# A change to a kernel

A Trainium2 kernel in raw Bass. Each change is traced through the code before it is run; then its result is given, and at the end why.

## The inputs

From the reference program:

~~~python
D_MODEL = 1024
BATCH = 1
SEQ = 256
DEPTH = 2
CHUNK = 64
PE_DIM = 256
EPS = 1e-6
M_HEADS = 4
M_DK = 256
M_DV = 256
M_QK = M_HEADS * M_DK
M_V = M_HEADS * M_DV
CONV_K = 4
R_HEADS = 4
R_DK = 256
R_DV = 512
R_QK = R_HEADS * R_DK
R_V = R_HEADS * R_DV
ROPE_BASE = 10000.0
D_FF = 4 * D_MODEL
IN_SIZES = (M_QK, M_QK, M_V, M_V, M_HEADS, M_HEADS, R_QK, R_QK, R_V, R_V, D_MODEL, D_MODEL)
N_IN = M_QK * 2 + M_V * 2 + M_HEADS * 2 + R_QK * 2 + R_V * 2 + D_MODEL * 2
F_GATE_OFFSET = M_QK * 2 + M_V * 2 + M_HEADS
GLA_HEADS = 4
GLA_VW = D_MODEL // 2
GLA_DV = GLA_VW // GLA_HEADS
GLA_KW = GLA_VW // 2
GLA_DK = GLA_KW // GLA_HEADS
GLA_LORA = 16
GLA_TAU = 16.0
GLA_CHUNK = 64
RWKV_W = D_MODEL - GLA_VW
RWKV_HEAD = 64
RWKV_HEADS = RWKV_W // RWKV_HEAD
RWKV_W_LORA = 32
RWKV_A_LORA = 32
RWKV_G_LORA = 96
RWKV_LNX_EPS = 64e-5
ATT_HEADS = 8
ATT_HEAD = D_MODEL // ATT_HEADS
IDX_HEADS = 8
IDX_DIM = 64
TOPK_MAX = 256
Q_BLOCK = 128
ROPE_THETA = 10000.0
NEG = -1e30
def setup_inputs(seed=0):
    out = dict(first_inputs(seed))
    for name, value in second_inputs(seed + 1).items():
        if name != "x":
            out[name + "_2"] = value
    return out
def setup_inputs(seed=0):
    import zlib
    import numpy as np
    out = dict(_drawn_inputs(seed))
    spreads = {}
    factors = {'conv_b': 5.812,
     'norm3_g': 3.933,
     'gla_a_b_2': 4.439,
     'gla_norm_g_2': 4.668,
     'rwkv_w2_2': 8.0,
     'rwkv_a0_2': 3.334,
     'rwkv_lnx_g_2': 2.856,
     'rwkv_lnx_b_2': 5.013}
    for name, (base, spread) in spreads.items():
        noise = np.random.default_rng([zlib.crc32(name.encode()), seed]).standard_normal(out[name].shape)
        drawn = base * np.exp(spread * noise) if base else spread * noise
        out[name] = __import__('jax').numpy.asarray(drawn.astype(out[name].dtype))
    for name, factor in factors.items():
        out[name] = (out[name] * factor).astype(out[name].dtype)
    return out
~~~

## The kernel

This version passes the check below. Parts that the changes do not touch are left out, as marked.

~~~python
from contextlib import ExitStack
import numpy as np
import concourse.bass as bass
from concourse import mybir
F32 = mybir.dt.float32
F32R = mybir.dt.float32r
U32 = mybir.dt.uint32
BF16 = mybir.dt.bfloat16
ALU = mybir.AluOpType
ACT = mybir.ActivationFunctionType
AXX = mybir.AxisListType.X
P = 128
# ... lines 13 to 15 left out
KD = D // P
# ... lines 17 to 39 left out
assert CHUNKS_A % 2 == 0 and TILES_A % RAW == 0
# ... lines 41 to 61 left out
assert LAYERS * ROWS_USED % RROW == 0
# ... lines 63 to 80 left out
CHUNK_T = 64
# ... lines 82 to 91 left out
CONST_EVEN = CONST_B["iota"][0]
CONST_LEAD = CONST_B["cos128"][0]
SMALL = 64
LEAD = 496
EVEN, EVEN_OUT, ODD, ODD_OUT = 0, 12, 148, 156
PEER_Q, PEER_UV = (16, 160), (20, 164)
TILES_B = 292
ALPHA = (2 * LAYERS) ** 0.25
LN_EPS, LNX_EPS = 1e-5, 64e-5
GH, GDK, GDV = 4, 64, 128
RH, RN = 8, 64
EW = 512
AH, AD = 8, 128
IH, ID = 8, 64
SELECT = 64
KEYS, PH, PK = 128, 8, 16
JH = KEYS // 2
PAIRS = JH // 2
GT = 4
HOT = 3
PARTS, HOT_PARTS = 3, 2
DENSE = 192
SPARSE = S - DENSE
GROUPS = DENSE // GT
SLOTS = PH * PK // 2
EXPERT_PAIRS = 2 * PAIRS
SETS = 16
SET_PAIRS = EXPERT_PAIRS // SETS
SET_J = 2 * SET_PAIRS
GATE_BANKS = (6, 7, 1, 2, 3)
# ... lines 122 to 130 stand in the diff
_g = 0
for _p in range(FIRST_GATED, LAST_GATED + 1):
    _units = (9,) if (_p - FIRST_GATED) % 2 else (5, UNITS - 1)
    GROUPS_IN[_p] = [(_u, _g + _i) for _i, _u in enumerate(_units)]
    _g += len(_units)
assert _g == GROUPS
# ... lines 137 to 150 stand in the diff
    return [g for u, g in GROUPS_IN.get(p, ()) if u == UNITS - 1]
def tile_of(q):
    n = q % EXPERT_PAIRS
    return n + PAIRS * (n // PAIRS) + PAIRS * (q // EXPERT_PAIRS)
ECOL = {}
_c = 0
for _name, _n in (("mu_side", 2), ("mu", 12), ("gla_a_b", 2), ("w0", 4), ("a0", 4), ("k_k", 4), ("k_a", 4), ("r_k", 4)):
    ECOL[_name] = _c
    _c += _n
ECOLS = _c
ORDER_B = [("gqk", EVEN, 1, "act"), ("gv", EVEN + 2, 1, "act"), ("gg", EVEN + 4, 1, "act"), ("r", EVEN + 6, 1, "act"),
           ("k", EVEN + 8, 1, "act"), ("v", EVEN + 10, 1, "act"), ("eout", EVEN_OUT, 2, "dve"), ("pq0", PEER_Q[0], 2, "act"),
           ("oqi", ODD, 1, "dve"), ("okv", ODD + 2, 1, "dve"), ("oq", ODD + 4, 2, "dve"), ("oout", ODD_OUT, 2, "dve"),
           ("pq1", PEER_Q[1], 2, "act")]
CHUNK_B, TILE_B, READ_B = {}, {}, []
for _name, _t, _n, _by in ORDER_B:
    for _i in range(_n):
        CHUNK_B[_name, _i] = len(READ_B)
        TILE_B[_name, _i] = _t + 2 * _i
        READ_B.append((_by, 1 + sum(b == _by for b, _ in READ_B)))
LO_BY_POOL = set(range(2, 25))
LO_COUNT = {}
_counts = {True: 0, False: LAYERS * TILES_A}
for _t in range(TILES_B):
    _by = _t in (EVEN_OUT, EVEN_OUT + 1) or any(_t - _first in LO_BY_POOL for _first in PEER_UV)
    _counts[_by] += 1
    LO_COUNT[_t] = (_by, _counts[_by])
LORA = 1024
G2, W2 = (slice(0, 96), slice(0, EW)), (slice(96, 128), slice(0, EW))
GA2, A2 = (slice(0, 32), slice(EW, EW + 256)), (slice(32, 64), slice(EW, 2 * EW))
EROW = {"gla_g": slice(0, GDV), "lnx_g": slice(GDV, GDV + EW), "lnx_b": slice(GDV + EW, GDV + 2 * EW)}
EROWS = GDV + 2 * EW
HALVES = tuple(slice(t * P, (t + 1) * P) for t in range(TT))
FT = EW // P
GP = GH // 2
CH = P // CHUNK_T
A_LAYER = {"conv_done": 8, "decay_ready": 4, "ff_hi": 8, "ff_lo": 8, "floor_ready": 1, "fm_ready": 1, "gate_mm": 6, "gate_held": 1,
           "gated": 14, "gi_ready": 1, "gw_split": 2, "gz_ready": 1, "half_done": 3, "hstd_ready": 2, "lf_ready": 1,
           "lnf_ready": 1, "m_ready": 1, "merged_ready": 2, "mmask_ready": 4, "pe_mm": 3, "pe_held": 2, "read_act": 16, "read_dve": 28,
           "rqk_ready": 4, "ry_read": 4, "score_done": 8, "sq_ready": 8, "stats_ready": 2, "std_ready": 6, "n_hi": 24, "n_lo": 24, "t_hi": 16,
           "t_lo": 16, "tap_ready": 8, "trans_done": 28, "weighed_ready": 8, "xn_ready": 12, "y_done": 8, "y_ready": 6}
def steps(*names):
    return {name: i + 1 for i, name in enumerate(names)}
EVEN_PE = steps("side", "la", "w", "a", "g", "scores", "keys", "kv", "o")
EVEN_ACT = steps("side", "gates", "lnexp", "w", "decays", "a", "keys", "squares", "kk", "copied", "std")
EVEN_DVE = steps("side", "la", "cumsum", "decayed", "scores", "states", "gla")
CHUNKS = TT * CH
LEVEL_STEPS = [f"{s}{n}" for n in range(LEVELS) for s in "xd"]
RW_PE = steps("sums", "norm", "nat", "lr", *LEVEL_STEPS[2:], "z", "y")
RW_ACT = steps("decays", "norm", "nat", "z", "std")
RW_DVE = steps("cumsum", "bonus", "norm", "tilde", *LEVEL_STEPS[1:], "stats")
ODD_PE = steps("it", "index0", "index1", "qt0", "qt1", "sums", "L00", "L10", "qt2", "qt3", "L01", "L11", "T00", "T01", "O00", "O01",
               "T10", "T11", "O10", "O11")
ODD_ACT = steps("it", "index0", "index1", "qt0", "qt1", "qt2", "qt3", "E00", "E01", "S00", "S01", "C00", "C01", "E10", "E11", "C10", "C11")
# ... lines 205 to 222 left out
class Common:
    def __init__(self, nc, ctx, weights):
        def sb(name, shape, dt=F32):
            return ctx.enter_context(nc.sbuf_tensor(name, shape, dt))
        def sem(name):
            return ctx.enter_context(nc.semaphore(name))
# ... lines 229 to 234 left out
        with nc.sbuf_tensor("gathered", [P, 4, D], F32) as gathered:
# ... lines 236 to 248 left out
def first_block(nc, ctx, m, x_in, rows, cols, bgate, p_t, w_pe, final_row, identity, consts_a):
# ... lines 250 to 253 left out
    def sem(name):
        return ctx.enter_context(nc.semaphore(name))
# ... lines 256 to 365 left out
    with nc.Block() as block:
# ... lines 367 to 376 left out
        def _(pool):
            pool.dma_start(ident, identity).then_inc(ident_loaded, 16)
            for layer in range(LAYERS):
# ... lines 380 to 385 left out
                for r in range(ROWS_USED):
# ... lines 387 to 393 left out
                    pool.dma_start(row[:, n % RROW, :], rows[layer, ROW_AT[r]].partition_broadcast(P)).then_inc(row_loaded[n % RROW], 16)
                    if n == RROW - 1:
                        for at in range(LAYERS):
                            for i, source in enumerate(GAIN_AT):
                                pool.dma_start(gains[:, at, i * KB:(i + 1) * KB], rows[at, source].rearrange("(k p) -> p k", p=P),
# ... lines 399 to 406 left out
        def _(pe):
# ... lines 408 to 503 left out
            for layer in range(LAYERS):
# ... lines 505 to 567 left out
                def turned_gates():
                    pe.wait_ge(gate_held, 1 + layer * A_LAYER["gate_held"])
                    for t in range(TT):
                        dst = psum[6][:, S + t * 8:S + (t + 1) * 8]
                        for part in range(2):
                            last = nc.tensor.matmul(dst, gate_t[:, t * P:(t + 1) * P], ident[0:16, part * 8:(part + 1) * 8], start=part == 0, stop=part == 1)
# ... lines 574 to 601 left out
                def attend(h0, width, values, qk_ready, v_chunk, y_read, between):
                    def outputs(h):
# ... lines 604 to 609 left out
                        nc.tensor.matmul(psum[6][:, 0:width], w[:, 0:P], values(0, h), start=True, stop=True)
                        nc.tensor.matmul(psum[7][:, 0:width], w[:, P:2 * P], values(0, h), start=True, stop=False)
                        nc.tensor.matmul(psum[7][:, 0:width], w[:, 2 * P:3 * P], values(1, h), start=False, stop=True).then_inc(y_done, 1)
# ... lines 613 to 672 left out
                for half, (one, two) in enumerate((("ffa1", "ffa2"), ("ffb1", "ffb2"))):
# ... lines 674 to 693 left out
        def _(act):
# ... lines 695 to 722 left out
            for layer in range(LAYERS):
# ... lines 724 to 891 left out
                for half, (one, two) in enumerate((("ffa1", "ffa2"), ("ffb1", "ffb2"))):
# ... lines 893 to 927 left out
        def _(dve):
# ... lines 929 to 934 left out
            for layer in range(LAYERS):
# ... lines 936 to 1208 left out
                for half, (one, two) in enumerate((("ffa1", "ffa2"), ("ffb1", "ffb2"))):
# ... lines 1210 to 1253 left out
def second_block(nc, ctx, m, base, erows, ecols, lora_w, side_w, keys, ln_rows, consts_b, spill, out):
    raw, w_hi, w_lo, x, act_hi, act_lo, ident, psum = m.raw, m.w_hi, m.w_lo, m.x, m.act_hi, m.act_lo, m.ident, m.psum
    raw_loaded, hi_ready, lo_ready, tile_used = m.raw_loaded, m.hi_ready, m.lo_ready, m.tile_used
    V, A = nc.vector, nc.scalar
# ... lines 1258 to 1260 left out
    def sem(name):
        return ctx.enter_context(nc.semaphore(name))
# ... lines 1263 to 1382 left out
    slots = sb("slots", [P, 3, SLOTS], F32, peer)
# ... lines 1384 to 1403 left out
    hid_index = sb("hid_index", [P, SLOTS], U32, summing)
    row_index = sb("row_index", [P, SLOTS], U32, summing)
    coef = sb("coef", [P, SLOTS], F32, summing)
    work_u = sb("work_u", [P, SLOTS], U32, summing)
    work = sb("work", [P, 4, SLOTS], F32, summing)
# ... lines 1409 to 1418 left out
    folded = m.gathered[:, 0, :]
# ... lines 1420 to 1423 left out
    before = {}
# ... lines 1425 to 1428 left out
        before[_k] = holder.get(buffer[_k])
# ... lines 1430 to 1444 left out
    tr_hi = sem("b_tr_hi")
    tr_lo = sem("b_tr_lo")
    half_done = sem("b_half_done")
    side_hi_ready, side_lo_ready = sem("side_hi_ready"), sem("side_lo_ready")
    read_act, read_dve = sem("b_read_act"), sem("b_read_dve")
    shifted_done = sem("shifted_done")
    even_pe, even_act, even_dve = sem("even_pe"), sem("even_act"), sem("even_dve")
    rw_pe, rw_act, rw_dve = sem("rw_pe"), sem("rw_act"), sem("rw_dve")
    rw_out = sem("rw_out")
    chain_pe, chain_dve = sem("chain_pe"), sem("chain_dve")
    keyed_pe, keyed_dve = sem("keyed_pe"), sem("keyed_dve")
    lrb_ready, inverse_begun = sem("lrb_ready"), sem("inverse_begun")
    bonus_pe, bonus_ready, yo_ready = sem("bonus_pe"), sem("bonus_ready"), sem("yo_ready")
    chain_act, chain_own = sem("chain_act"), sem("chain_own")
    centre_dve, centred_act = sem("centre_dve"), sem("centred_act")
    values_pe, values_act = sem("values_pe"), sem("values_act")
    odd_pe, odd_act, odd_dve = sem("odd_pe"), sem("odd_act"), sem("odd_dve")
    att_hi, att_lo = sem("att_hi"), sem("att_lo")
    ln_var, ln_std = sem("ln_var"), sem("ln_std")
    s_done, s_read = sem("s_done"), sem("s_read")
    best_ready = sem("best_ready")
    exp_ready = sem("exp_ready")
    sel_ready = sem("sel_ready")
    sel_t, ijg_ready = sem("sel_t"), sem("ijg_ready")
    hot_eq = sem("hot_eq")
    hot_ready = sem("hot_ready")
    gates_done = sem("gates_done")
    gates_read = sem("gates_read")
    applied = sem("applied")
    weighed = sem("weighed")
# ... lines 1475 to 1481 stand in the diff
    chunk_done, low_copied, chunk_summed, tokens_ready = sem("chunk_done"), sem("low_copied"), sem("chunk_summed"), sem("tokens_ready")
    gelu_ready = sem("gelu_ready")
    c_hi_ready, c_lo_ready = sem("c_hi_ready"), sem("c_lo_ready")
    out_stored = m.out_stored
    def normed(n, t, half=1):
        return TT + 2 * TT * n + 2 * t + half + 1
    def wait_read(eng, c):
        by, count = READ_B[c]
        eng.wait_ge(read_act if by == "act" else read_dve, count)
    def wait_lo(eng, k):
        by_pool, count = LO_COUNT[k - base] if k >= base else (False, k + 1)
        eng.wait_ge(lo_pool if by_pool else lo_ready, count)
    block = ctx.enter_context(nc.Block())
    @block.sync
    def _(sp):
        def stream(first, end, source):
            for k in range(first, end):
                wait_lo(sp, k - RAW)
                sp.dma_start(raw[:, k % RAW, :], m.weights[source + k - first]).then_inc(raw_loaded[k % RAW], 16)
        at = base + RAW
        for layer in range(LAYERS):
            first = base + PEER_UV[layer]
            stream(at, first, at)
            for q in range(2 * EXPERT_PAIRS):
                k = first + q
                stream(k, k + 1, first + tile_of(q))
                for s in range(SETS):
                    if q == SET_PAIRS * s + SET_PAIRS + RAW:
                        if s == 0 and layer:
                            sp.wait_ge(row_used, SLOTS * layer)
                        sp.wait_ge(gelu_ready, EXPERT_PAIRS * layer + SET_PAIRS * (s + 1))
                        sp.dma_start(spill[s], staged[:, s % 2, :, :].rearrange("p j t -> p (j t)")).then_inc(spilled[s % 2], 16)
            at = first + 2 * EXPERT_PAIRS
# ... lines 1515 to 1521 left out
    def _(pool):
# ... lines 1523 to 1529 left out
        def ln_load(n):
            pool.dma_start(ln_rows_at[n][:, 0, :], ln_rows[2 * n].partition_broadcast(P)).then_inc(ln_loaded, 16)
            pool.dma_start(ln_rows_at[n][:, 1, :], ln_rows[2 * n + 1].partition_broadcast(P)).then_inc(ln_loaded, 16)
# ... lines 1533 to 1557 left out
        pool.wait_ge(tr_lo, 8)
        ln_load(0)
        pool.dma_start(keys_sb, keys[0]).then_inc(keys_loaded, 16)
        def peer_layer(layer):
            first, g0 = base + PEER_UV[layer], GROUPS * layer
            def weigh(g):
                pool.wait_ge(hot_eq, g0 + g + 1)
                if g >= HOT_PARTS:
                    pool.wait_ge(gates_done, g0 + g + 1 - HOT_PARTS)
                for n in range(PARTS):
                    ins = nc.gpsimd.tensor_tensor(hot_g[:, g % HOT_PARTS, n, :, :], hot_j[:, g % HOT, :, :],
                                                  gate_parts[:, n, g * GT:(g + 1) * GT].unsqueeze(2).broadcast_to([P, GT, KEYS]), ALU.mult)
                ins.then_inc(hot_ready, 1)
            for q in range(FIRST_GATED):
                if q in LO_BY_POOL:
                    lo(first + q)
            pool.wait_ge(sel_ready, 2 * layer + 2)
            for n in range(2):
                pool.dma_start(slots[n * SPARSE:(n + 1) * SPARSE, :, :],
                               sel[P - SPARSE:P, 1, :, n * SLOTS:(n + 1) * SLOTS]).then_inc(slots_loaded, 16)
            for g in range(HOT_PARTS):
                weigh(g)
            for p in range(FIRST_GATED, LAST_GATED + 1):
                for g in mid_groups(p):
                    if g + HOT_PARTS < GROUPS:
                        weigh(g + HOT_PARTS)
                if p + 2 in LO_BY_POOL:
                    lo(first + p + 2)
                for g in end_groups(p):
                    if g + HOT_PARTS < GROUPS:
                        weigh(g + HOT_PARTS)
# ... lines 1589 to 1595 stand in the diff
                if r >= ROW_BUFS:
                    pool.wait_ge(row_used, SLOTS * layer + r + 1 - ROW_BUFS)
                pool.indirect_dma_start(row_bufs[r % ROW_BUFS], None, all_rows,
                                        bass.IndirectOffsetOnAxis(row_index[:, r:r + 1], 0)).then_inc(row_loaded[r % ROW_BUFS], 16)
            pool.wait_ge(index_ready, layer + 1)
            pool.wait_ge(tile_used, first + EXPERT_PAIRS)
            for r in range(3):
# ... lines 1603 to 1616 stand in the diff
        pool.wait_ge(x_ready, normed(1, TT - 1))
        ln_load(2)
        pool.wait_ge(att_lo, 2 * TT)
        pool.dma_start(keys_sb, keys[1]).then_inc(keys_loaded, 16)
        peer_layer(1)
    @block.tensor
    def _(pe):
        mm = nc.tensor.matmul
        def high_of(ki, split):
            if ki % 2 == 0:
                pe.wait_ge(tr_hi, split + ki // 2 + 1)
        def low_of(ki, split):
            if ki % 2 == 0:
                pe.wait_ge(tr_lo, split + ki // 2 + 1)
        wide_ident = ident.unsqueeze(1).broadcast_to([P, CW // P, P])
        def warm(bank, n):
            for _ in range(n):
                mm(psum[bank][:, :], ident, wide_ident, start=True, stop=True)
        def lead_in(bank):
            nc.tensor.transpose(psum[bank][:, 0:P], ident, ident)
        def natural(name, i, tiles=(0, 1), split=None, half=None):
            c, k0 = CHUNK_B[name, i], base + TILE_B[name, i]
            if c >= 2:
                wait_read(pe, c - 2)
            if half is not None:
                for t in range(TT):
                    dst = psum[2 * (c % 2) + t][:, :]
                    for j in tiles:
                        k = k0 + j
                        blocks = [(j * KB + kk_, slice(kk_ * CW, (kk_ + 1) * CW)) for kk_ in range(KB)]
                        pe.wait_ge(hi_ready, k + 1)
# ... lines 1648 to 1828 left out
        for t in range(TT):
            by_dve("tilde", t)
            for n, src in enumerate((ar[:, :, 0, HALVES[t]], bt[:, :, HALVES[t]], kt[:, :, HALVES[t]])):
# ... lines 1832 to 1901 left out
        for t in range(TT):
            by_dve(f"d{LEVELS - 1}", t)
            for f in range(FT):
                for e in range(2):
                    hs, es = slice((2 * f + e) * RN, (2 * f + e + 1) * RN), slice(e * RN, (e + 1) * RN)
                    for c, cs in enumerate(chunks):
# ... lines 1908 to 1913 left out
        def corrections(t):
            for f, e, hs, es, fs in head_of:
                for c, cs in enumerate(chunks):
# ... lines 1917 to 1979 left out
        def turn_mixed(part):
            for t in range(TT):
                if part:
                    pe.wait_ge(rw_out, t + 1)
                for b in range(KD // 4):
                    for k in (2 * b, 2 * b + 1):
                        last = nc.tensor.transpose(psum[MIXED[2 * part + b]][:, (k % 2) * S + t * P:(k % 2) * S + (t + 1) * P],
                                                   ymix[:, t, part * EW + k * P:part * EW + (k + 1) * P], ident)
                    if t == TT - 1:
                        last.then_inc(tr_done, 1)
        def first_output(part, j):
            k = base + TILE_B["eout", 0] + j
            if part == "w_lo":
# ... lines 1993 to 1995 left out
            for kk_ in range(KB):
                ki, ws = j * KB + kk_, slice(kk_ * CW, (kk_ + 1) * CW)
                if part == "hi":
                    high_of(ki, 4)
                if part == "act_lo":
                    low_of(ki, 4)
                for t in range(TT):
                    last = mm(psum[2 * (CHUNK_B["eout", 0] % 2) + t][:, :], (act_lo if part == "act_lo" else act_hi)[:, ki, HALVES[t]],
                              (w_lo if part == "w_lo" else w_hi)[:, k % SPLIT, ws],
                              start=part == "hi" and ki == 0, stop=part == "act_lo" and ki == KD - 1)
# ... lines 2006 to 2017 left out
        def peer_layer(layer, split):
# ... lines 2019 to 2029 left out
            tile, g0, p0, w0 = base + PEER_UV[layer], GROUPS * layer, EXPERT_PAIRS * layer, len(WEIGHED) * layer
# ... lines 2031 to 2069 left out
            def sums(o, c, of, low):
                for jj in range(2):
                    ws, n = slice(jj * D + c * P, jj * D + (c + 1) * P), 1 if low else 2
                    last = mm(psum[OUT_BANKS[c]][:, 0:n * DENSE], of[:, ws], c_split[:, o % 2, jj, 0:n, :].rearrange("p n s -> p (n s)"),
                              start=o == 0 and jj == 0 and not low, stop=low and jj == 1 and o == EXPERT_PAIRS - 1)
                return last
            def output(o):
                k = tile + EXPERT_PAIRS + o
# ... lines 2078 to 2094 left out
            def last_output():
                o, k = EXPERT_PAIRS - 1, tile + 2 * EXPERT_PAIRS - 1
# ... lines 2097 to 2109 left out
            for p in range(EXPERT_PAIRS):
# ... lines 2111 to 2119 left out
            for o in range(EXPERT_PAIRS - 1):
# ... lines 2121 to 2133 left out
        for n, src in enumerate((kn, kid)):
# ... lines 2135 to 2216 left out
    def _(act):
        do = Order(act, act_own)
# ... lines 2219 to 2235 left out
        def layer_norm(n, tokens=range(TT)):
            for t in tokens:
                act.wait_ge(ln_var, TT * n + t + 1)
                do(A.activation(small[:, 32 + t:33 + t], small[:, 25 + 2 * t:26 + 2 * t], ACT.Sqrt, bias=cst("ln_eps")), ln_std)
# ... lines 2240 to 2290 left out
        for n, name in enumerate("rkv"):
# ... lines 2292 to 2329 left out
        for t in range(TT):
            by_pe("nat", t)
            for n, name in enumerate("abk"):
# ... lines 2333 to 2363 left out
        layer_norm(0, (0,))
        stream("eout", 1, (0,))
        layer_norm(0, (1,))
        def peer_layer(layer, t0):
# ... lines 2368 to 2382 left out
            tile, g0, p0, w0 = base + PEER_UV[layer], GROUPS * layer, EXPERT_PAIRS * layer, len(WEIGHED) * layer
# ... lines 2384 to 2400 left out
            def upper(o):
# ... lines 2402 to 2404 left out
                if o > 1:
                    act.wait_ge(tile_used, tile + EXPERT_PAIRS + o - 1)
# ... lines 2407 to 2410 left out
            for q in range(2 * EXPERT_PAIRS):
                if q < EXPERT_PAIRS:
                    for g in mid_groups(q):
                        stage(g)
                    if q == CHOSEN:
                        upper(0)
                        upper(1)
                elif q + 2 < 2 * EXPERT_PAIRS:
                    upper(q - EXPERT_PAIRS + 2)
                if q == EXPERT_PAIRS - 1:
# ... lines 2421 to 2423 left out
                elif q > TRIPLE - 3 and q < 2 * EXPERT_PAIRS - 2:
                    split_hi(tile + q + 2)
                if q < EXPERT_PAIRS - 1:
# ... lines 2427 to 2438 left out
            for c in range(KD):
                if c < KD - 1:
                    act.wait_ge(chunk_done, (KD - 1) * layer + c + 1)
                else:
                    act.wait_ge(tile_used, tile + 2 * EXPERT_PAIRS)
                A.activation(low_sums[:, c, :], psum[OUT_BANKS[c]][:, DENSE:2 * DENSE], ACT.Copy).then_inc(low_copied, 1)
        peer_layer(0, 8)
        layer_norm(1, (0,))
        split_hi(base + ODD)
        layer_norm(1, (1,))
# ... lines 2449 to 2506 left out
        layer_norm(2, (0,))
        stream("oout", 1, (0,))
        layer_norm(2, (1,))
        peer_layer(1, 16)
        layer_norm(3)
    @block.vector
    def _(dve):
        do = Order(dve, dve_own)
# ... lines 2515 to 2532 left out
                                   act_hi[:, ks, :].rearrange("p k s -> p (k s)").bitcast(F32), ALU.subtract), tr_lo)
        def residual(t, n, src, signal=None):
            xs = x[:, t, n * CW:(n + 1) * CW]
            do(V.scalar_tensor_tensor(out=xs, in0=xs, scalar=ALPHA, in1=src, op0=ALU.mult, op1=ALU.add), signal)
            do.also(V.bn_stats(small[:, 40 + 12 * t + 6 * n:46 + 12 * t + 6 * n], xs))
        def layer_norm(n, inputs):
            dve.wait_ge(ln_loaded, 32 * (n + 1))
            for t in range(TT):
                inputs(t)
                do.settle()
                st = small[:, 40 + 12 * t:52 + 12 * t].rearrange("p (c k) -> p c k", c=2)
                do(V.bn_aggr(small[:, 24 + 2 * t:26 + 2 * t], st), ln_var)
                do.also(V.scalar_tensor_tensor(out=x[:, t, :], in0=x[:, t, :], scalar=small[:, 24 + 2 * t:25 + 2 * t], in1=ln_rows_at[n][:, 0, :],
                                               op0=ALU.subtract, op1=ALU.mult))
                dve.wait_ge(ln_std, TT * n + t + 1)
                do.also(V.reciprocal(small[:, 34 + t:35 + t], small[:, 32 + t:33 + t]))
                do.settle()
                for cs in (slice(0, CW), slice(CW, D)):
                    do(V.scalar_tensor_tensor(out=x[:, t, cs], in0=x[:, t, cs], scalar=small[:, 34 + t:35 + t], in1=ln_rows_at[n][:, 1, cs],
                                              op0=ALU.mult, op1=ALU.add), x_ready)
        def mixed(name, halves):
            def inputs(t):
                if t == 0:
                    dve.wait_ge(half_done, halves + 1)
                else:
                    taken(name, 1)
                residual(t, 1, bank(name, 1, t)[:, :], read_dve if t else None)
            return inputs
        def expert_residual(layer, t, n):
            dve.wait_ge(tokens_ready, 2 * layer + n + 1)
            rows, cs = P if t == 0 else DENSE - P, slice(n * CW, (n + 1) * CW)
# ... lines 2564 to 2569 stand in the diff
        split_t(0)
        split_lo(base + 1)
        stream("gqk", 0, (0,))
        dve.wait_ge(side_hi_ready, 1)
        do(V.tensor_tensor(side_lo[:, :, :].rearrange("p k n -> p (k n)"), side_raw[:, :, :].rearrange("p k n -> p (k n)"),
                           side_hi[:, :, :].rearrange("p k n -> p (k n)").bitcast(F32), ALU.subtract), side_lo_ready)
        stream("gqk", 0, (1,))
        dve.wait_ge(b_const, 48)
        dve.wait_ge(even_loaded, 48)
        def shift(dst, n, mu, signal):
            do(V.tensor_tensor(dst, sh[:, 0:n, 0:S], sh[:, 0:n, 1:], ALU.subtract))
            for f in range(n):
                do(V.scalar_tensor_tensor(out=dst[:, f, :], in0=dst[:, f, :], scalar=mu(f), in1=sh[:, f, 1:], op0=ALU.mult, op1=ALU.add),
                   signal if f == n - 1 else None)
        dve.wait_ge(even_act, EVEN_ACT["side"])
        do(V.memset(sh[:, :, 0:1], 0.0))
        shift(side_t[:, :, :], 2, lambda f: ecolumn("mu_side", f), even_dve)
        stream("gv", 0)
        dve.wait_ge(even_act, EVEN_ACT["lnexp"])
        for g in range(GP):
            do(V.tensor_scalar(la[:, g, :], psum[5][:, g * S:(g + 1) * S], ecolumn("gla_a_b", g), 0.0, ALU.add, ALU.min))
        do(V.tensor_tensor(la[:, :, :], la[:, :, :], lb[:, :, :], ALU.subtract), even_dve)
        for g in range(GP):
            do(V.tensor_tensor_scan(qin[:, g, :], cst("keep"), la[:, g, :], 0.0, ALU.mult, ALU.add))
        do(V.tensor_copy(la[:, :, :], qin[:, :, :]))
        for g in range(GP):
            sums = la[:, g, :].rearrange("p (c s) -> p c s", s=CHUNK_T)
            do(V.tensor_tensor(lb[:, g, :].rearrange("p (c s) -> p c s", s=CHUNK_T), sums,
                               bcast(sums[:, :, CHUNK_T - 1:CHUNK_T], [P, CH * TT, CHUNK_T]), ALU.subtract), even_dve if g else None)
        stream("gg", 0)
        def by_act(step, t):
# ... lines 2601 to 2614 left out
        do(V.scalar_tensor_tensor(out=qs[:, :, :], in0=gqk[:, 0:2, :], scalar=GDK ** -0.5, in1=eb[:, :, :], op0=ALU.mult, op1=ALU.mult))
# ... lines 2616 to 2661 left out
        def gla_out(n):
            t, part = n // 3, n % 3
            if part == 0:
# ... lines 2665 to 2667 left out
            if part == 2:
                do(V.tensor_tensor(ymix[:, t, 0:EW], ymix[:, t, 0:EW], gsil[:, t, :], ALU.mult), even_dve if t else None)
                return
            for h in (2 * part, 2 * part + 1):
# ... lines 2672 to 2746 left out
        for n in range(CHUNKS):
# ... lines 2748 to 2750 left out
            if n < CHUNKS - 1:
                end = (n + 1) * CHUNK_T - 1
                dve.wait_ge(chain_pe, 2 * n + 2)
                do(V.tensor_tensor(held[n], psum[GROWN[n % CH]][:, 0:FT * RN].rearrange("p (f s) -> p f s", f=FT),
                                   bcast(pinc[:, :, end:end + 1], [P, FT, RN]), ALU.mult), chain_dve)
# ... lines 2756 to 2770 left out
        layer_norm(0, mixed("eout", 0))
        stream("eout", 1, (0,))
        def peer_layer(layer, t0):
# ... lines 2774 to 2819 left out
            tile, g0, p0 = base + PEER_UV[layer], GROUPS * layer, EXPERT_PAIRS * layer
# ... lines 2821 to 2832 left out
                at = hid[:, 0:2 * PAIRS_BEFORE[g], g * GT:(g + 1) * GT]
                V.tensor_tensor(at, src[:, 0:2 * PAIRS_BEFORE[g], :], at, ALU.mult).then_inc(applied, 1)
                if g + HOT < GROUPS:
                    one_hot(g + HOT)
            def weigh(p):
                dve.wait_ge(gelu_ready, p0 + p + 1)
                n = TOKENS_BEFORE[p]
                at, src = pairs_of(p, 1)[:, :, 0:n], psum[4 + p % 2][:, :].rearrange("p (j s) -> p j s", j=2)[:, :, 0:n]
                V.tensor_tensor(at, src, at, ALU.mult).then_inc(weighed, 1)
            def lower(o):
                dve.wait_ge(c_hi_ready, p0 + o + 1)
                V.tensor_tensor(c_split[:, o % 2, :, 1, :], pairs_of(o, 1), c_split[:, o % 2, :, 0, :].bitcast(F32), ALU.subtract).then_inc(c_lo_ready, 1)
            at_i, at_j = slots[:, 0, :], slots[:, 1, :]
            token, offset, row, whole = coef[:, 0:1], work[:, 0, :], work[:, 1, :], work[:, 2, :]
            def value_indices():
                do(V.tensor_tensor(work[:, 0:2, :], ident.rearrange("p (h n) -> p h n", h=2),
                                   bcast(cst("iota")[:, 0:SLOTS].unsqueeze(1), [P, 2, SLOTS]), ALU.mult))
                do(V.reduce_sum(token, work[:, 0:2, :].rearrange("p h n -> p (h n)"), AXX))
                do(V.tensor_scalar(offset, at_i, float(SET_J * SPARSE), token, ALU.mult, ALU.add))
                do(V.scalar_tensor_tensor(out=offset, in0=at_j, scalar=float(SPARSE), in1=offset, op0=ALU.mult, op1=ALU.add))
                do(V.tensor_copy(hid_index[:, :], at_j))
                do(V.tensor_scalar(work_u[:, :], hid_index[:, :], 3, None, ALU.logical_shift_right))
                do(V.tensor_copy(whole, work_u[:, :]))
                do(V.tensor_scalar(work_u[:, :], hid_index[:, :], 1, None, ALU.logical_shift_right))
                do(V.scalar_tensor_tensor(out=offset, in0=whole, scalar=float(SET_J * SPARSE * (P - 1)), in1=offset, op0=ALU.mult, op1=ALU.add))
                do(V.tensor_copy(hid_index[:, :], offset))
            def row_indices():
                do(V.tensor_copy(whole, work_u[:, :]))
                do(V.tensor_scalar(row, at_j, float(JH), float(PAIRS * 2 * P), ALU.is_ge, ALU.mult))
                do(V.scalar_tensor_tensor(out=row, in0=whole, scalar=float(2 * P - 2), in1=row, op0=ALU.mult, op1=ALU.add))
                do(V.scalar_tensor_tensor(out=row, in0=at_i, scalar=2.0, in1=row, op0=ALU.mult, op1=ALU.add))
# ... lines 2864 to 2873 stand in the diff
                if r == 0:
                    ins = V.tensor_scalar(acc, row_bufs[slot], coef[:, r:r + 1], None, ALU.mult)
                else:
# ... lines 2877 to 2888 stand in the diff
            do(V.reduce_sum(gsum[:, :], best[:, :, :, :].rearrange("p t h k -> p (t h) k"), AXX))
            do(V.reciprocal(gsum[:, :], gsum[:, :]))
            for t in range(TT):
                do(V.tensor_tensor(sel[:, t, 2, :].rearrange("p (h k) -> p h k", h=PH), best[:, t, :, :],
                                   bcast(gsum[:, t * PH:(t + 1) * PH].unsqueeze(2), [P, PH, PK]), ALU.mult), sel_ready)
            split_lo(tile + FIRST_GATED)
            dve.wait_ge(ijg_ready, 2 * layer + 2)
            dve.wait_ge(slots_loaded, 32 * (layer + 1))
            for t in range(TT):
                ts = slice(t * P, min((t + 1) * P, DENSE))
                do.also(V.tensor_tensor(gate_rest[:, ts], psum[6 + t][:, 2 * P:2 * P + ts.stop - ts.start], gate_parts[:, 0, ts], ALU.subtract))
            do.settle()
            do(V.tensor_copy(gate_parts[:, 1, :], gate_rest[:, :]))
            do(V.tensor_tensor(gate_parts[:, 2, :], gate_rest[:, :], gate_parts[:, 1, :], ALU.subtract))
            for g in range(HOT):
                one_hot(g)
            for q in range(FIRST_GATED - 1, 2 * EXPERT_PAIRS):
                if q < EXPERT_PAIRS:
                    for g in mid_groups(q):
                        apply(g)
                    if q == INDEXED:
                        value_indices()
                    if q == INDEXED + 1:
                        row_indices()
                    if q == CHOSEN:
                        lower(0)
                        lower(1)
                else:
                    o = q - EXPERT_PAIRS
                    if o + 2 < EXPERT_PAIRS:
# ... lines 2919 to 2926 stand in the diff
                    split_lo(tile + q + 2)
                if q < EXPERT_PAIRS - 1:
                    if q in WEIGHED:
                        weigh(q)
                    for g in end_groups(q):
                        apply(g)
# ... lines 2933 to 2943 stand in the diff
        def rope(dst, src, width, t, signal=None):
            w = width // 2
            heads = dst.shape[1] // width
            cut = lambda ap: ap.rearrange("p (h n) -> p h n", n=width)
            step = AD // width
            cos = bcast(cst("cos128")[:, t * 64:(t + 1) * 64:step].unsqueeze(1), [P, heads, w])
            sin = bcast(cst("sin128")[:, t * 64:(t + 1) * 64:step].unsqueeze(1), [P, heads, w])
            x1, x2 = cut(src)[:, :, 0:w], cut(src)[:, :, w:width]
            o1, o2 = cut(dst)[:, :, 0:w], cut(dst)[:, :, w:width]
            r1, r2 = (rtmp[:, n, 0:heads * w].rearrange("p (h n) -> p h n", n=w) for n in range(2))
            do.also(V.tensor_tensor(o1, x1, cos, ALU.mult))
            do.also(V.tensor_tensor(r1, x2, sin, ALU.mult))
            do.also(V.tensor_tensor(o2, x2, cos, ALU.mult))
            do.also(V.tensor_tensor(r2, x1, sin, ALU.mult))
            do.settle()
            do.also(V.tensor_tensor(o1, o1, r1, ALU.subtract))
            do(V.tensor_tensor(o2, o2, r2, ALU.add), signal)
            do.settle()
        def turn_q(i):
            taken("oq", i)
            for t in range(TT):
                rope(qn[:, t, i * CW:(i + 1) * CW], bank("oq", i, t)[:, :], AD, t, read_dve if t else None)
        def index_score():
            dve.wait_ge(odd_act, ODD_ACT["index0"])
            for h in range(IH):
                wh = wi[:, 0, h:h + 1]
                if h == 0:
                    do(V.tensor_scalar(score[:, 0, 0:P], rel[:, 0, h, 0:P], wh, None, ALU.mult))
                else:
                    do(V.scalar_tensor_tensor(out=score[:, 0, 0:P], in0=rel[:, 0, h, 0:P], scalar=wh, in1=score[:, 0, 0:P], op0=ALU.mult, op1=ALU.add))
# ... lines 2974 to 3037 left out
        select_end(0)
        stream("oq", 0, (1,))
        turn_q(0)
        turn_q(1)
        dve.sem_inc(odd_dve, 1)
        select_begin(1)
        select_rounds(1, 3)
        masked_logits(0, 0)
        select_rounds(1, 3)
        masked_logits(0, 1)
        inverse_sums(0)
        select_rounds(1, SELECT // 8 - 6)
        select_end(1)
        inverse_sums(1)
        masked_logits(1, 0)
        masked_logits(1, 1)
        for hh in range(2):
            weights(1, hh)
        stream("oq", 1, (0,))
        for n, (t, hh) in enumerate(PARTS_OF_HEADS):
            hs = slice(4 * hh, 4 * hh + 4)
            dve.wait_ge(att_hi, n + 1)
            do(V.tensor_tensor(act_lo[:, hs, HALVES[t]], psum[4 + 2 * t + hh][:, :].rearrange("p (h s) -> p h s", h=4),
                               act_hi[:, hs, HALVES[t]].bitcast(F32), ALU.subtract), att_lo)
        stream("oq", 1, (1,))
        stream("oout", 0, (0,))
        taken("oout", 0)
        residual(0, 0, bank("oout", 0, 0)[:, :])
        stream("oout", 0, (1,))
        residual(1, 0, bank("oout", 0, 1)[:, :], read_dve)
# ... lines 3068 to 3074 stand in the diff
    with ctx:
        m = Common(nc, ctx, weights)
        spill = nc.dram_tensor("spill", (SETS, P, SET_J * SPARSE), F32, kind="Internal").ap()
        first_block(nc, ctx, m, x_in, rows, cols, bgate, p_t, w_pe, final_row, identity, consts_a)
        second_block(nc, ctx, m, LAYERS * TILES_A, erows, ecols, lora_w, side_w, keys, ln_rows, consts_b, spill, out)
def _weight_tiles(w):
    k, n = w.shape
    return w.reshape(k // (KB * P), KB, P, n // CW, CW).transpose(3, 0, 2, 1, 4).reshape(-1, P, TW)
def _cols(v):
    return v.reshape(-1, P).T
def _constants_a():
    p, t = np.arange(P)[:, None], np.arange(P)[None, :]
    log_gamma = np.log(1.0 - 2.0 ** (-5.0 - np.arange(HEADS)))
    decay = []
    for h in range(HEADS):
        near = np.where(t >= p, np.exp(np.maximum(t - p, 0) * log_gamma[h]), 0.0)
        far = np.exp((t + P - p) * log_gamma[h])
        decay += [near, far, near]
    inv = np.float32(10000.0) ** (-np.arange(0, 256, 2, dtype=np.float32) / np.float32(256))
    ang = inv[:, None] * np.arange(S, dtype=np.float32)[None, :]
    sel = np.zeros((P, HEADS * P))
    for h in range(HEADS):
        sel[h, h * P:(h + 1) * P] = 1.0
    parts = {"cum": t >= p, "ones": np.ones((P, P)), "mask": np.where(t >= p, 0.0, NEG),
             "decay": np.concatenate(decay, 1) / 16.0, "cos": np.cos(ang.astype(np.float64)), "sin": np.sin(ang.astype(np.float64)), "headsel": sel,
             "eps": np.full((P, 1), EPS), "one": np.ones((P, 1))}
    return np.concatenate([np.asarray(parts[n], np.float32) for n in CONST_A], 1)
def _first_block_arrays(i):
    w = []
    rows, cols, bgate = [], [], []
    for l in range(LAYERS):
# ... lines 3106 to 3113 left out
        part = lambda name: np.concatenate([w_in[:, at[n]] for n in both.get(name, (name,))], 1)
# ... lines 3115 to 3117 left out
        for name, _, _ in ORDER_A:
            w.append(_weight_tiles(ws[name] if name in ws else part(name)))
        g = {"mo": i["m_norm_g"][l], "rg": i["r_norm_g"][l]}
        for name, n in (("mv", 2), ("mo", 2), ("gm", 2), ("rv", 4), ("rg", 4), ("gr", 2), ("ffb2", 2)):
            b = i["b_ff2"][l] if name == "ffb2" else b_in[at[name]]
            for c in range(n):
                rows.append(b[c * CW:(c + 1) * CW])
                if name in g:
                    rows.append(g[name][c * CW:(c + 1) * CW])
# ... lines 3127 to 3132 left out
    return {
        "x_in": i["x"][0].reshape(TT, P, D).transpose(1, 0, 2),
        "rows": np.stack(rows).reshape(LAYERS, ROWS_A, CW),
# ... lines 3136 to 3186 left out
    for layer in range(LAYERS):
# ... lines 3188 to 3217 left out
~~~

## The check

Each version is built for the chip and then run in the instruction-level simulator with its race detector on. The run must end, and the outputs must be finite and agree with the reference within bounds. A version can fail by a data race, a semaphore race, a deadlock, NaN or inf, wrong values, a read of memory that it has not written, or a refusal by the build. The simulator fills memory that was never written with NaN and refuses most reads of bytes that still belong to an earlier tile.

## Change 1, to the kernel above

~~~diff
--- before.py
+++ after.py
@@ -122,9 +122,9 @@
 OUT_BANKS = (6, 7, 0, 1, 2, 3, 4, 5)
 TOKEN_BANKS = ((6, 7), (0, 1))
 TRIPLE = 21
-FIRST_GATED, LAST_GATED = 25, 56
-INDEXED = 58
-CHOSEN = 60
+FIRST_GATED, LAST_GATED = 26, 57
+INDEXED = 59
+CHOSEN = 61
 SELECTED = 23
 UNITS = 2 * KD
 GROUPS_IN = {}
@@ -137,14 +137,13 @@
 PAIRS_BEFORE = {_h: _p + (_u == UNITS - 1) for _p in GROUPS_IN for _u, _h in GROUPS_IN[_p]}
 TOKENS_BEFORE = [GT * sum(PAIRS_BEFORE[_h] <= _p for _h in range(GROUPS)) for _p in range(EXPERT_PAIRS)]
 WEIGHED = [_p for _p in range(EXPERT_PAIRS) if TOKENS_BEFORE[_p]]
-FIRST_ROWS, ROWS_OVER = 4, 57
+FIRST_ROWS, ROWS_OVER = 4, 56
 ROWS_BY = [min(SLOTS, max(0, -(-(_o + 1 - FIRST_ROWS) * SLOTS // ROWS_OVER))) for _o in range(EXPERT_PAIRS)]
-FOLDED = EXPERT_PAIRS - 2
+FOLDED = EXPERT_PAIRS - 4
 ROW_BUFS = 6
 HID_ROWS = {3: 3, 4: 6, 5: 8}
-BATCH_ENDS = (4, 8, 16, 24, 32, 40, 48, 56, 64)
-BATCH_OF = [next(n for n, end in enumerate(BATCH_ENDS) if e < end) for e in range(SLOTS)]
-assert ROWS_BY[FOLDED - 2] == SLOTS
+COEF_BATCH, COEF_SEMS = 4, 8
+assert ROWS_BY[FOLDED - 1] == SLOTS
 def mid_groups(p):
     return [g for u, g in GROUPS_IN.get(p, ()) if u < UNITS - 1]
 def end_groups(p):
@@ -1475,7 +1474,7 @@
     spilled = [sem(f"spilled{b}") for b in range(2)]
     slots_loaded = sem("slots_loaded")
     index_ready = sem("index_ready")
-    coef_loaded = [sem(f"coef_loaded{b}") for b in range(len(BATCH_ENDS))]
+    coef_loaded = [sem(f"coef_loaded{b}") for b in range(COEF_SEMS)]
     row_loaded = [sem(f"expert_row{b}") for b in range(ROW_BUFS)]
     row_used = sem("row_used")
     fold_loaded = sem("fold_loaded")
@@ -1589,7 +1588,7 @@
             def hidden_values(first_slot, n):
                 for e in range(first_slot, min(first_slot + n, SLOTS)):
                     pool.indirect_dma_start(coef[:, e:e + 1], None, all_hidden,
-                                            bass.IndirectOffsetOnAxis(hid_index[:, e:e + 1], 0)).then_inc(coef_loaded[BATCH_OF[e]], 16)
+                                            bass.IndirectOffsetOnAxis(hid_index[:, e:e + 1], 0)).then_inc(coef_loaded[e // COEF_BATCH % COEF_SEMS], 16)
             def row(r):
                 if r in HID_ROWS:
                     pool.wait_ge(c_lo_ready, EXPERT_PAIRS * layer + HID_ROWS[r])
@@ -1603,14 +1602,13 @@
                 row(r)
             for b in range(2):
                 pool.wait_ge(spilled[b], 16 * (SETS // 2) * (layer + 1))
-            hidden_values(0, BATCH_ENDS[0])
-            values = BATCH_ENDS[0]
+            hidden_values(0, COEF_BATCH)
+            values = COEF_BATCH
             for r in range(3, SLOTS):
                 row(r)
                 hidden_values(values, 2 if r < ROW_BUFS else 1)
                 values += 2 if r < ROW_BUFS else 1
-                if r == SLOTS // 2:
-                    ln_load(2 * layer + 1)
+            ln_load(2 * layer + 1)
             pool.wait_ge(row_used, SLOTS * (layer + 1))
             pool.dma_start(folded[P - SPARSE:P, :], acc[0:SPARSE, :]).then_inc(fold_loaded, 16)
         peer_layer(0)
@@ -2564,6 +2562,9 @@
             do(V.scalar_tensor_tensor(out=x[0:rows, t, cs], in0=x[0:rows, t, cs], scalar=ALPHA, in1=psum[TOKEN_BANKS[t][n]][0:rows, :],
                                       op0=ALU.mult, op1=ALU.add))
             do.also(V.bn_stats(small[:, 40 + 12 * t + 6 * n:46 + 12 * t + 6 * n], x[:, t, cs]))
+        def rest_of_tokens(layer, t):
+            for n in range(0 if t else 1, 2):
+                expert_residual(layer, t, n)
         def ecolumn(name, i):
             return ecol[:, ECOL[name] + i:ECOL[name] + i + 1]
         split_lo(base)
@@ -2864,10 +2865,10 @@
                 do(V.scalar_tensor_tensor(out=row, in0=at_j, scalar=float((tile + PAIRS) * 2 * P), in1=row, op0=ALU.add, op1=ALU.add))
                 do(V.tensor_copy(row_index[:, :], row), index_ready)
             def accumulate(r):
-                b, used = BATCH_OF[r], SLOTS * layer
-                if r == 0 or BATCH_OF[r - 1] < b:
-                    bs = slice(r, BATCH_ENDS[b])
-                    dve.wait_ge(coef_loaded[b], 16 * (BATCH_ENDS[b] - r) * (layer + 1))
+                b, used = r // COEF_BATCH, SLOTS * layer
+                if r % COEF_BATCH == 0:
+                    bs = slice(r, r + COEF_BATCH)
+                    dve.wait_ge(coef_loaded[b % COEF_SEMS], 16 * COEF_BATCH * (SLOTS // COEF_BATCH // COEF_SEMS * layer + b // COEF_SEMS + 1))
                     do(V.tensor_tensor(coef[:, bs], coef[:, bs], slots[:, 2, bs], ALU.mult))
                 slot = r % ROW_BUFS
                 dve.wait_ge(row_loaded[slot], 16 * (layer * len(range(slot, SLOTS, ROW_BUFS)) + r // ROW_BUFS + 1))
@@ -2877,12 +2878,14 @@
                     dve.wait_ge(row_used, used + r)
                     ins = V.scalar_tensor_tensor(out=acc, in0=row_bufs[slot], scalar=coef[:, r:r + 1], in1=acc, op0=ALU.mult, op1=ALU.add)
                 ins.then_inc(row_used, 1)
-            def fold():
+            def fold(part):
                 rows = slice(P - SPARSE, P)
+                if part:
+                    dve.wait_ge(fold_loaded, 16 * (layer + 1))
+                    do(V.tensor_tensor(x[rows, 1, :], x[rows, 1, :], folded[rows, :], ALU.add))
+                    return
                 dve.wait_ge(row_used, SLOTS * (layer + 1))
                 do(V.scalar_tensor_tensor(out=x[rows, 1, :], in0=x[rows, 1, :], scalar=ALPHA, in1=acc[rows, :], op0=ALU.mult, op1=ALU.add))
-                dve.wait_ge(fold_loaded, 16 * (layer + 1))
-                do(V.tensor_tensor(x[rows, 1, :], x[rows, 1, :], folded[rows, :], ALU.add))
             for t in range(TT):
                 choose(t)
             dve.wait_ge(exp_ready, layer + 1)
@@ -2919,8 +2922,8 @@
                         lower(o + 2)
                     for r in range(ROWS_BY[o - 1] if o else 0, ROWS_BY[o]):
                         accumulate(r)
-                    if o == FOLDED:
-                        fold()
+                    if o in (FOLDED, FOLDED + 1):
+                        fold(o - FOLDED)
                 if q == EXPERT_PAIRS - 1:
                     weigh(q)
                 if q + 2 not in LO_BY_POOL and q < 2 * EXPERT_PAIRS - 2:
@@ -2933,11 +2936,9 @@
             for c in range(KD):
                 dve.wait_ge(low_copied, KD * layer + c + 1)
                 V.tensor_tensor(turned[:, c, :], psum[OUT_BANKS[c]][:, 0:DENSE], low_sums[:, c, :], ALU.add).then_inc(chunk_summed, 1)
-                if c == KD - 2:
-                    expert_residual(layer, 0, 0)
-            expert_residual(layer, 1, 0)
+            expert_residual(layer, 0, 0)
         peer_layer(0, 8)
-        layer_norm(1, lambda t: expert_residual(0, t, 1))
+        layer_norm(1, lambda t: rest_of_tokens(0, t))
         split_lo(base + ODD)
         split_t(12)
         split_lo(base + ODD + 1)
@@ -3068,7 +3069,7 @@
         layer_norm(2, mixed("oout", 1))
         stream("oout", 1, (0,))
         peer_layer(1, 16)
-        layer_norm(3, lambda t: expert_residual(1, t, 1))
+        layer_norm(3, lambda t: rest_of_tokens(1, t))
 def program(nc, x_in, weights, rows, cols, bgate, p_t, w_pe, final_row, identity, consts_a, erows, ecols, lora_w, side_w, keys, ln_rows,
             consts_b, out):
     ctx = ExitStack()
~~~

### Trace

1. Hunks, in order.
 - Constants: FIRST_GATED 25→26, LAST_GATED 56→57, INDEXED 58→59, CHOSEN 60→61.
 - ROWS_OVER 57→56, FOLDED 62→60. BATCH_ENDS and BATCH_OF give way to COEF_BATCH = 4 and COEF_SEMS = 8. The assert is re-aimed.
 - `coef_loaded`: nine semaphores become eight.
 - `hidden_values`: new semaphore index.
 - `ln_load(2 * layer + 1)` moves from r == 32 to after the row loop.
 - New `rest_of_tokens`.
 - `accumulate`: new batch wait and slice.
 - `fold(part)`: split in two, at o = 60 and o = 61.
 - The tail runs `expert_residual(layer, 0, 0)` only, after all chunk sums. Both expert layer norms use `rest_of_tokens`.

2. Constants and asserts. KEYS = 128 gives JH = 64, PAIRS = 32, EXPERT_PAIRS = 64, and SLOTS = 64. p runs 26..57, which is 32 values: 16 with two units and 16 with one, so 48 groups = GROUPS = 192/4. `ROWS_BY[59]` = ceil(56*64/56) = 64, so the new assert holds. ROWS_BY[3] = 0 and ROWS_BY[4] = 2. These asserts do not stop the build.

3. Shared coefficient semaphores: can batch b+8 raise the count before batch b has been waited for? The queue issues value 0..3, then two per row for r = 3, 4, 5 (ten values), then one per row, so row r issues e = r+4 from r = 6. Batch b+8 begins with e = 32+4b, at r = 28+4b. Before that, `pool.wait_ge(row_used, SLOTS * layer + r + 1 - ROW_BUFS)` requires 23+4b accumulations in the layer. Accumulation 4b, which follows the wait for batch b, is among them.

4. Wait values: the multiplier is 64/4/8 = 2 per layer. Batch 0 in layer 0 waits for 64, batch 8 for 128, batch 0 in layer 1 for 192, batch 15 for 256. Each is the full total of all DMAs issued on that semaphore so far. The Trainium skill's DMA page warns that a shared semaphore may reach a threshold through a later DMA's partial completions; step 3 keeps later DMAs out. The last trip r = 63 asks for values past 63, and `min(first_slot + n, SLOTS)` cuts them off.

5. Does the accumulation stall because its values come too late? At accumulate(4), batch 1 (e = 4..7) is needed; rows 3 and 4 issue e = 4..7, and neither needs `row_used` since r < 6. At accumulate(8), e = 11 comes with row 7, which needs row_used 2. At accumulate(60), e = 63 comes with row 59, which needs row_used 54. All available.

6. Fold. The last accumulation is at o = 59, so `dve.wait_ge(row_used, SLOTS * (layer + 1))` at o = 60 can be met. The pool waits for the same count and loads `folded`; nothing on that path waits for fold(0). fold(1) waits `fold_loaded` 16*(layer+1). It reads x rows written by fold(0) through `do`, the ordering wrapper, whose body is left out. `ln_load` now runs before the fold DMA on the pool and waits for nothing in its printed body. Whether `ln_rows_at[1]` overlays other storage is in left-out lines.

7. Residuals. `rest_of_tokens` gives t = 0: n = 1, and t = 1: n = 0, 1. With (0, 0) in the tail, each of four parts is done once. `tokens_ready` thresholds 2*layer+1 and +2 are unchanged. The bn_stats slots 40+12t+6n are all filled before bn_aggr. For t = 1 the residual covers rows 0..63, fold covers 64..127, and fold(1) precedes it on the same engine.

8. FIRST_GATED also places weight splits. Which engine makes the low part of each expert tile? `LO_BY_POOL = set(range(2, 25))`, not in the diff: tiles 2..24 by the pool. LO_COUNT assigns every other peer tile, tile 25 included, to `lo_ready` in tile order.
 - Pool: `for q in range(FIRST_GATED)` with `if q in LO_BY_POOL` still yields 2..24. In the gated loop p+2 starts at 28, giving none.
 - Vector: `split_lo(tile + FIRST_GATED)`, then the loop from q = FIRST_GATED-1 with `split_lo(tile + q + 2)`.
 - Before: 25, then q = 24 gives 26, on to q = 125 giving 127: 103 tiles, 25..127.
 - After: 26, then q = 25 gives 27, on to 127: 102 tiles. Tile 25 is split by neither printed sequence.

9. Could tile 25 be split elsewhere? From `for t in range(TT): choose(t)` to the gated loop every vector line is printed, and only `split_lo(tile + FIRST_GATED)` is there. `choose` and the start of `peer_layer` are partly left out. In the passing version an unconditional split of 25 there would have made it twice and pushed the count off, so only a line that depends on FIRST_GATED could supply it. None is printed.

10. Consequence by counts. Tile 25 expects the value that the split of 26 now produces; tile 26 expects that of 27; in general tile n is released by the split of n+1. Consumers of 26..126 are merely late by one tile, while tile 25 would be used with an old low slot. Tile 127 expects one increment more than has been made.

11. Who waits for tile 127? The tensor engine handles it in `last_output`, with k = tile + 2*EXPERT_PAIRS - 1; its wait line is left out. Printed around it: ACT's last chunk has `act.wait_ge(tile_used, tile + 2 * EXPERT_PAIRS)` before `low_copied`. The vector engine waits `dve.wait_ge(low_copied, KD * layer + c + 1)` for c = 7 and makes no more splits until `split_lo(base + ODD)` after `peer_layer(0, 8)`. If the tensor engine waits for the low part of 127 by count, the three wait on each other. The sync queue uses the same table through `wait_lo(sp, k - RAW)`, so raw refills are held by the missing increment too: the refill of tile 127's raw slot waits for it.

12. Could the chain lock earlier? Each split comes about two tiles ahead of use (q handles q+2), so a one-tile lag leaves some lead through the middle. The end is where no later split can fill the gap.

13. Weighing. The coefficient semaphores, the fold and the residuals trace clean. The move of FIRST_GATED past the unchanged LO_BY_POOL leaves tile 25 unsplit and `lo_ready` one short in the first expert layer, on every schedule. The forecast is a hang near the end of that layer, before any output could be compared. The remaining doubt is a left-out split that depends on FIRST_GATED.

Verdict before the run: it deadlocks (chance of passing: 17 in 100).

### Result

The version deadlocked.

~~~text
DeadlockException: Deadlock detected!
simulate(): machine quiescent with 60 timeline(s) still parked — deadlock:
  core 0 I-12032: parked on SemWait { wait: SyncWait { sync_type: semaphore, id: 105, ant_name: Some("lo_ready"), wait_mode: sem_ge_imm, wait_value: Some(323), wait_reg: None }, receive_overhead_ns: 0 }
  core 0 I-13138: parked on SemWait { wait: SyncWait { sync_type: semaphore, id: 107, ant_name: Some("x_ready"), wait_mode: sem_ge_imm, wait_value: Some(10), wait_reg: None }, receive_overhead_ns: 8 }
  core 0 I-21993: parked on SemWait { wait: SyncWait { sync_type: semaphore, id: 105, ant_name: Some("lo_ready"), wait_mode: sem_ge_imm, wait_value: Some(323), wait_reg: None }, receive_overhead_ns: 29 }
~~~

## Trying a fix

Steps 8 to 11 found it. Two printed waits want lo_ready 323, likely tile 127 of layer 0; x_ready 10 is normed(1, TT - 1), after that layer. The other 57 parked entries are not shown. The vector queue must split tile 25 before 26, as LO_COUNT assigns it.

~~~diff
--- before.py
+++ after.py
@@ -2895,4 +2895,5 @@
                 do(V.tensor_tensor(sel[:, t, 2, :].rearrange("p (h k) -> p h k", h=PH), best[:, t, :, :],
                                    bcast(gsum[:, t * PH:(t + 1) * PH].unsqueeze(2), [P, PH, PK]), ALU.mult), sel_ready)
+            split_lo(tile + FIRST_GATED - 1)
             split_lo(tile + FIRST_GATED)
             dve.wait_ge(ijg_ready, 2 * layer + 2)
~~~

Tiles 25, 26 and then 27 to 127 give 103 vector splits per expert layer, matching LO_COUNT in both layers. Tile 25 was split at this place before the change, and the failing run evidently passed the split of 26 there. The main doubt is a hidden second fault: bank 0 is now read for t = 1 only after the layer norm of t = 0, and left-out tensor lines might reuse that bank early. Chance of passing: 80 in 100.

The patched version passed the check.

The run confirms that the missing split was the fault. The patch cures it: the vector engine makes all 103 splits from tile 25 to tile 127 and no line of the change is taken back. The 103 is not the whole count per expert layer: `LO_COUNT` also puts tiles 0 and 1 on `lo_ready`, and their splits stand in left-out lines. Raising the bound in `LO_BY_POOL` to 26 would instead give tile 25 to the pool, and `LO_COUNT` would follow. The literal 25 there stays tied to `FIRST_GATED - 1` by hand. The feared early reuse of bank 0, guessed from left-out lines, did not show in the simulator; the patched version was not run on a chip.

## Why change 1 failed

The rule, that the number of increments must reach the awaited count, comes from the code. Before the change `FIRST_GATED` equalled the end of `range(2, 25)`, so the pool's last tile, 24, and the vector engine's first tile after it, 25, met without a gap. A chip would hang too, since the counts are fixed in the program (not run).

The trace in hindsight. Step 8 decided it. Recounted, steps 2 to 5 hold: 48 groups, `ROWS_BY[59]` = 64, coefficient waits 64, 128, 192 and 256, and e = r + 4 from row 6.

Step 9 called `choose` partly left out, but no line of its body is printed; the step rested on that and on unprinted parts of `peer_layer`. The deadlock, together with the patched version, which adds the one split and passes, settles that no unseen line split tile 25. Step 11 left the tensor engine's wait conditional; the two waits for 323 fit tile 127 if the left-out `LAYERS * TILES_A` is 200, though the engines are not named. Step 12's guess that the lock comes at the end fits those waits, and the wait for `x_ready` 10 if it is the pool's. The patched version keeps the coefficient, fold and residual changes, so steps 3 to 7 stand in the simulator.

To carry over. When a constant that marks where one engine takes over tiles from another is moved, check every literal that encodes the same boundary, here `range(2, 25)` beside `FIRST_GATED`, and count splits made against splits awaited up to the last tile.
